# A change to a kernel

A Trainium2 kernel in Tile. Each change is traced through the code before it is run; then its result is given, and at the end why.

## The inputs

From the reference program:

~~~python
D_MODEL = 1024
BATCH = 1
SEQ = 256
DEPTH = 1
GRID_W = 64
CTX_LEN = 256
D_MIX = D_MODEL
GROUP_W = D_MIX // 4
HY_W = GROUP_W
SC_W = GROUP_W
GLA_HEADS = 4
GLA_DV = GROUP_W // GLA_HEADS
GLA_DK = GLA_DV // 2
GLA_QK = GLA_HEADS * GLA_DK
GLA_V = GLA_HEADS * GLA_DV
GLA_RANK = 16
GLA_TAU = 16.0
GDN_HEADS = 4
GDN_DK = GROUP_W // GDN_HEADS
GDN_DV = GDN_DK
GDN_KW = GDN_HEADS * GDN_DK
GDN_VW = GDN_HEADS * GDN_DV
HY_EMB = 33
HY_HID = 64
HY_DECAY_TARGET = 1e-2
HY_FAST_PCT = 0.3
HY_SLOW_PCT = 1.5
CHUNK = 64
N_EXPERTS = 32
TOP_K = 4
D_EXPERT = D_MODEL
SWIGLU_LIMIT = 7.0
SWIGLU_ALPHA = 1.702
LN_EPS = 1e-5
RMS_EPS = 1e-6
L2_EPS = 1e-6
DN_ALPHA = (2 * DEPTH) ** 0.25
DN_BETA = (8 * DEPTH) ** -0.25
HY_COLS = 3 * HY_W
SC_COLS = 3 * SC_W
GLA_COLS = 2 * GLA_QK + 2 * GLA_V + 2 * GLA_RANK
GDN_COLS = 2 * GDN_KW + 2 * GDN_VW + 4 * GDN_HEADS
D_IN = HY_COLS + SC_COLS + GLA_COLS + GDN_COLS
kernel_name = 'hybrid_hyena_conv_gla_gdn_moe_diffusion_trunk'
~~~

The reference program's inputs, by name, type and shape:

~~~text
x: float32 [1, 256, 1024]
c: float32 [1, 1024]
ctx: float32 [1, 256, 1024]
c_ctx: float32 [1024]
w_ada: float32 [1, 1024, 6144]
b_ada: float32 [1, 6144]
w_in: float32 [1, 1024, 3376]
hy_conv_w: float32 [1, 3, 768]
hy_conv_b: float32 [1, 768]
hy_w1: float32 [1, 33, 64]
hy_b1: float32 [1, 64]
hy_w2: float32 [1, 64, 64]
hy_b2: float32 [1, 64]
hy_w3: float32 [1, 64, 64]
hy_b3: float32 [1, 64]
hy_w4: float32 [1, 64, 512]
hy_freq: float32 [1, 3, 64]
hy_d: float32 [1, 256]
sc_conv_w: float32 [1, 3, 256]
gla_w_a: float32 [1, 2, 16, 128]
gla_b_a: float32 [1, 2, 128]
gla_norm_w: float32 [1, 64]
gdn_conv_w: float32 [1, 3, 768]
gdn_a_log: float32 [1, 2, 4]
gdn_dt_bias: float32 [1, 2, 4]
gdn_norm_w: float32 [1, 64]
w_out: float32 [1, 1024, 1024]
ln1_g: float32 [1, 1024]
ln1_b: float32 [1, 1024]
w_router: float32 [1, 1024, 32]
b_router: float32 [1, 32]
w_gate: float32 [1, 32, 1024, 1024]
b_gate: float32 [1, 32, 1024]
w_up: float32 [1, 32, 1024, 1024]
b_up: float32 [1, 32, 1024]
w_down: float32 [1, 32, 1024, 1024]
b_down: float32 [1, 32, 1024]
ln2_g: float32 [1, 1024]
ln2_b: float32 [1, 1024]
~~~

## The kernel

This version passes the check below. Parts that the changes do not touch are left out, as marked.

~~~python
import math
from contextlib import ExitStack
import numpy as np
import concourse.bass as bass
import concourse.tile as tile
from concourse import mybir
from concourse._compat import with_exitstack
F32 = mybir.dt.float32
F32R = mybir.dt.float32r
F16 = mybir.dt.float16
I32 = mybir.dt.int32
U8 = mybir.dt.uint8
AF = mybir.ActivationFunctionType
OP = mybir.AluOpType
AX = mybir.AxisListType
PSUM = bass.MemoryType.PSUM
ET = mybir.EngineType
T = 256
D = 1024
NE = 32
# ... lines 21 to 26 left out
def pack(d):
    off, o, parts = {}, 0, []
# ... lines 29 to 33 left out
def shape_constants():
# ... lines 35 to 40 left out
    gt = (loc[:, None] > loc[None, :]) & same
# ... lines 42 to 48 left out
    sel = np.stack([np.repeat((half == p)[:, None], 64, 1) for p in range(2)], 1).reshape(128, 128)
# ... lines 50 to 72 left out
    for l in range(6):
        b = 1 << l
        pair = (i[:, None] // (2 * b)) == (i[None] // (2 * b))
        up = pair & (i[:, None] % (2 * b) < b) & (i[None] % (2 * b) >= b)
# ... lines 77 to 88 left out
    def fold(x):
        return x.reshape(2, 128, 256).transpose(1, 0, 2)
# ... lines 91 to 103 left out
    dft = np.concatenate([fold(x).reshape(128, -1) for x in (c, s, c.T / 256.0, -s.T / 256.0)], 1)
    return cons, off, cons2, off2, masks, np.ascontiguousarray(flt.astype(np.float32)), np.ascontiguousarray(dft.astype(np.float32))
CONS, COFF, CONS2, COFF2, MASKS, FLT, DFT = shape_constants()
def layouts(inp):
# ... lines 108 to 122 left out
    def conv(w):
        return w.reshape(3, -1, 128).transpose(2, 1, 0).reshape(128, -1)
# ... lines 125 to 131 left out
    vb = {
        'gconv': conv(g['gdn_conv_w'][0]), 'hconv': conv(g['hy_conv_w'][0]), 'hcb': cols(g['hy_conv_b'][0]),
        'sconv': conv(g['sc_conv_w'][0]), 'hyd': cols(g['hy_d'][0]),
# ... lines 135 to 138 left out
    vc = {
        'ln2g': cols(g['ln2_g'][0]), 'ln2b': cols(g['ln2_b'][0]),
        'br': np.broadcast_to(g['b_router'][0][None], (128, 32)),
        'wr': g['w_router'][0].reshape(8, 128, 32).transpose(1, 0, 2).reshape(128, 256),
# ... lines 143 to 146 left out
    B, ob = pack(vb)
    Cc, oc = pack(vc)
    xt = np.stack([g['x'][0].T.reshape(8, 128, T), g['ctx'][0].T.reshape(8, 128, T)], 2)
    arr = {
        'xT': np.ascontiguousarray(xt.transpose(1, 0, 2, 3).reshape(128, 8, 2 * T)),
        'x': np.ascontiguousarray(g['x'][0]),
        'va': A, 'vb': B, 'vc': Cc, 'cons': CONS, 'cons2': CONS2, 'masks': MASKS, 'flt': FLT, 'dft': DFT,
        'rows': np.ascontiguousarray(np.stack([g['ln1_g'][0], g['ln1_b'][0]], 0).reshape(1, 2 * D)),
        'w_ada': g['w_ada'][0], 'w_in': g['w_in'][0], 'w_out': g['w_out'][0],
        'w_gate': g['w_gate'][0], 'w_up': g['w_up'][0], 'w_down': g['w_down'][0], 'b_down': g['b_down'][0],
# ... lines 157 to 159 left out
def trunk(ctx: ExitStack, tc: tile.TileContext, I, out, offs, dbg=None, nexp=NE):
    nc = tc.nc
    V, S_, P_, G_ = nc.vector, nc.scalar, nc.tensor, nc.gpsimd
    oa, ob, oc = offs
    def dump(name, ap):
        if dbg and name in dbg:
            nc.sync.dma_start(dbg[name], ap)
    def width(o):
        return sum(n for _, n in o.values())
    cst = ctx.enter_context(tc.tile_pool(name="cst", bufs=1))
    ringa = ctx.enter_context(tc.tile_pool(name="ringa", bufs=1))
# ... lines 171 to 178 stand in the diff
    def t512(name, dt=F32):
        return tp.tile([128, 512], dt, tag="f2", name=name)
    def t256(name):
        return tp.tile([128, 256], F32, tag="f1", name=name)
    def small(name, n=32):
# ... lines 184 to 195 stand in the diff
    nva = width(oa)
    va, flt = early[:, 0:nva], early[:, nva:nva + 2304]
    load(va, I['va'])
    xT = I['xT'].rearrange("p (g k) t -> g p k t", g=2)
    xus = []
    for i, tag in enumerate(("kvT", "kw")):
        x = fp.tile([128, 4, 512], F32, tag=tag, name=f"xu{i}")
        load(x, xT[i])
        xus.append(x)
    load(flt, I['flt'])
    def A(k):
        o, n = oa[k]
        return va[:, o:o + n]
# ... lines 209 to 217 stand in the diff
    S_.activation(sT, A('c'), AF.Silu)
    mod = cst.tile([128, 6, 8, 2], F32, name="mod")
    bada = cst.tile([128, 48], F32, name="bada")
    V.tensor_copy(bada, A('b_ada'))
    def ada(sec, nv):
        us = load_ada(sec)
# ... lines 224 to 230 stand in the diff
        if sec in (1, 4):
            V.tensor_single_scalar(mod[:, sec, :, 0:nv], mod[:, sec, :, 0:nv], 1.0, op=OP.add)
    ada(0, 2)
    ada(1, 2)
    vb = fp.tile([128, width(ob)], F32, name="vb")
    load(vb, I['vb'])
    cons2 = cst.tile(list(I['cons2'].shape), F32, name="cons2")
    load(cons2, I['cons2'])
    cons = fp.tile(list(I['cons'].shape), F32, name="cons")
    masks = fp.tile(list(I["masks"].shape), U8, name="masks")
# ... lines 241 to 244 left out
    def Cv(k):
        o, n = oc[k]
        return vc[:, o:o + n]
    def C(k):
        if k in COFF2:
            o, n = COFF2[k]
            return cons2[:, o:o + n]
        o, n = COFF[k]
        return cons[:, o:o + n]
    ident = C('ident')
    identr = cst.tile([128, 128], F32R, name="identr")
    V.tensor_copy(identr, ident)
# ... lines 257 to 262 left out
    def sine(dst, ps, lyr):
        a = t256(f"sna{lyr}")[0:64]
        V.tensor_scalar(a, ps[0:64, 0:256], A('hb')[0:64, lyr:lyr + 1], A('hf')[0:64, lyr:lyr + 1], op0=OP.add, op1=OP.mult)
        n = t256(f"snn{lyr}")[0:64]
# ... lines 267 to 271 left out
        S_.activation(dst, a, AF.Sin)
    hid = flt[0:33, 2048:2304]
    for lyr, (wn, kk) in enumerate((('hw1', 33), ('hw2', 64), ('hw3', 64))):
        ps = bank(f"pshy{lyr}")
        P_.matmul(ps[0:64, 0:256], A(wn)[0:kk, :], hid, start=True, stop=True)
        h = t256(f"hid{lyr}")[0:64]
# ... lines 278 to 281 left out
        ps = bank(f"pshk{t}")
# ... lines 283 to 286 left out
    for t in range(2):
        ab = t512(f"habs{t}")
        S_.activation(ab, kfb[:, t], AF.Abs)
        P_.matmul(psl, C('ones'), ab, start=(t == 0), stop=(t == 1))
    l1 = t256("l1")
# ... lines 292 to 295 left out
    G_.tensor_tensor(ks[:, :, 0:256], kfb[:, :, 0:256], kfb[:, :, 256:512], op=OP.add)
    G_.tensor_tensor(ks[:, :, 256:512], kfb[:, :, 256:512], kfb[:, :, 0:256], op=OP.subtract)
    kre = fp.tile([128, 2, 256], F32, tag="kre", name="kre")
    kim = fp.tile([128, 2, 256], F32, tag="kim", name="kim")
    for i, (mat, kdst) in enumerate(((fC, kre), (fS, kim))):
        ps = bank(f"psK{i}")
        for m in range(2):
            for t in range(2):
                P_.matmul(ps[:, m * 256:(m + 1) * 256], mat[:, t, m * 128:(m + 1) * 128], ks[:, t, i * 256:(i + 1) * 256],
                          start=(m == 0 and t == 0), stop=(t == 1), skip_group_check=True)
        V.tensor_tensor(kdst, ps.rearrange("p (m c) -> p m c", m=2), l1.unsqueeze(1).to_broadcast([128, 2, 256]), op=OP.mult)
    xhs = [fp.tile([128, 4, 512], F32R, tag=f"p8{c}", name=f"xh{c}") for c in "ab"]
    xls = [fp.tile([128, 4, 512], F32R, tag=f"p8{c}", name=f"xl{c}") for c in "cd"]
    xh = [xhs[k // 4][:, k % 4] for k in range(8)]
    xl = [xls[k // 4][:, k % 4] for k in range(8)]
    for k in range(8):
        x = xus[k // 4][:, k % 4]
        for s in range(2):
            sl = slice(s * T, (s + 1) * T)
            V.tensor_scalar(x[:, sl], x[:, sl], mod[:, 1, k, s:s + 1], mod[:, 0, k, s:s + 1], op0=OP.mult, op1=OP.add)
        S_.activation(xh[k], x, AF.Copy)
        V.tensor_sub(xl[k], x, xh[k])
# ... lines 318 to 329 stand in the diff
        V.tensor_sub(hl_[:, 1, 0:n], src, hl_[:, 0, 0:n])
        return hl_[:, 0], hl_[:, 1]
    def mm3(ps, ah, al, bh, bl, start, stop):
        P_.matmul(ps, ah, bh, start=start, stop=False, skip_group_check=True)
        P_.matmul(ps, al, bh, start=False, stop=False, skip_group_check=True)
        P_.matmul(ps, ah, bl, start=False, stop=stop, skip_group_check=True)
    def proj_cols(name, u, nch, ntok):
        per = 512 // ntok
# ... lines 338 to 344 stand in the diff
        return dst
# ... lines 346 to 352 stand in the diff
        return dst
    def conv3(dst, src, w, ctx_too, bias=None):
        if bias is None:
            S_.activation(dst, src, AF.Copy, scale=w[:, 1:2])
        else:
            S_.activation(dst, src, AF.Identity, scale=w[:, 1:2], bias=bias)
        regs = [(slice(0, T), 4)] + ([(slice(T, 2 * T), 1)] if ctx_too else [])
        for sl, r in regs:
            d = dst[:, sl].rearrange("p (r t) -> p r t", r=r)
# ... lines 362 to 365 left out
    def rsqrt(dst, src, n, name, mul, eps, post=1.0):
        xe, y, u = small(f"rsx{name}", n), small(f"rsy{name}", n), small(f"rsu{name}", n)
        V.tensor_scalar(xe, src, mul, eps, op0=OP.mult, op1=OP.add)
        S_.activation(y, xe, AF.Ln)
        S_.activation(y, y, AF.Exp, scale=-0.5)
        V.tensor_tensor(u, xe, y, op=OP.mult)
        V.tensor_tensor(u, u, y, op=OP.mult)
        V.tensor_scalar(u, u, -0.5 * post, 1.5 * post, op0=OP.mult, op1=OP.add)
        V.tensor_tensor(dst, y, u, op=OP.mult)
    uA = load_in("uA", [(GDN0 + 256, GDN0 + 768)])
    uB = load_in("uB", [(GLA0 + 128, GLA0 + 512), (GLA0 + 768, GLA0 + 800), (GDN0 + 1024, GDN0 + 1040)])
    load(cons, I['cons'])
    mst = fp.tile(list(I["masks"].shape), I32, tag="hy", name="mst")
    load(mst, I['masks'])
    G_.tensor_copy(masks, mst)
    load(vc, I['vc'])
# ... lines 382 to 385 left out
    for c, ps in enumerate(dA):
        conv3(kvT[:, c], ps, gw[:, 2 + c], True)
        S_.activation(kvT[:, c], kvT[:, c], AF.Silu)
    dB = proj_toks("B", uB, 432, range(4))
    kvs = fp.tile([128, 4, 432], F32, name="kvs")
    for t, ps in enumerate(dB):
        S_.activation(kvs[:, t], ps[:, 0:432], AF.Copy)
    dump('kvs', kvs)
    dC_ = proj_cols("C", uC, 3, 256)
# ... lines 395 to 399 left out
    S_.activation(glq, dC_[2], AF.Copy, scale=32.0 ** -0.5)
    uD = load_in("uD", [(GLA0 + 512, GLA0 + 768), (GDN0 + 768, GDN0 + 1024)])
    dD = proj_toks("D", uD, 512, range(2))
    zr = fp.tile([128, 2, 512], F32, name="zr")
    for t, ps in enumerate(dD):
        S_.activation(zr[:, t], ps, AF.Silu)
    G_.tensor_tensor(zr, zr, Bv('nw').unsqueeze(1).to_broadcast([128, 2, 512]), op=OP.mult)
    yT = yp.tile([128, 8, 256], F32, tag="yT", name="yT")
    uE = load_in("uE", [(SC0, SC0 + 512)])
# ... lines 409 to 415 stand in the diff
    dE = proj_cols("E", uE, 4, 256)
    bgs = fp.tile([128, 4, 256], F32, tag="e4a", name="bgs")
    for c in range(4):
        S_.activation(bgs[:, c], dE[c], AF.Copy)
    dF = proj_cols("F", uF, 4, 256)
    for c in range(2):
        u = t256(f"scu{c}")
        V.tensor_tensor(u, dF[c], bgs[:, 2 + c], op=OP.mult)
        w = t256(f"scw{c}")
        conv3(w, u, sw[:, c], False)
        G_.tensor_tensor(yT[:, 2 + c], w, bgs[:, c], op=OP.mult)
# ... lines 427 to 433 left out
    G_.tensor_tensor(zT, hyu[:, 2:4], hyu[:, 4:6], op=OP.mult)
    ps = bank("pszt")
    for t in range(2):
        for c in range(2):
            P_.transpose(ps[:, t * 256 + c * 128:t * 256 + (c + 1) * 128], zT[:, c, t * 128:(t + 1) * 128], ident)
    S_.activation(zk, ps.rearrange("p (t c) -> p t c", t=2), AF.Copy)
    zf = []
    for i, mat in enumerate((dC, dS)):
        ps = bank(f"psZf{i}")
        for m in range(2):
            for t in range(2):
                P_.matmul(ps[:, m * 256:(m + 1) * 256], mat[:, t, m * 128:(m + 1) * 128], zk[:, t], start=(m == 0 and t == 0), stop=(t == 1), skip_group_check=True)
        zf.append(ps.rearrange("p (m c) -> p m c", m=2))
    def m2(name):
        return t512(name).rearrange("p (m c) -> p m c", m=2)
    yre, ta = m2("yre"), m2("ta")
    V.tensor_tensor(yre, zf[0], kre, op=OP.mult)
    V.tensor_tensor(ta, zf[1], kim, op=OP.mult)
    V.tensor_tensor(yre, yre, ta, op=OP.add)
    yim, tb = m2("yim"), m2("tb")
    V.tensor_tensor(yim, zf[0], kim, op=OP.mult)
    V.tensor_tensor(tb, zf[1], kre, op=OP.mult)
    V.tensor_tensor(yim, yim, tb, op=OP.subtract)
    ps = bank("psyh")
    for c in range(2):
        for m in range(2):
            P_.matmul(ps[:, c * 256:(c + 1) * 256], yre[:, m, c * 128:(c + 1) * 128], dCi[:, m], start=(c == 0 and m == 0), stop=False, skip_group_check=True)
            P_.matmul(ps[:, c * 256:(c + 1) * 256], yim[:, m, c * 128:(c + 1) * 128], dSi[:, m], start=False, stop=(m == 1), skip_group_check=True)
    for c in range(2):
        ya = t256(f"ya{c}")
        V.scalar_tensor_tensor(ya, zT[:, c], Bv('hyd')[:, c:c + 1], ps[:, c * 256:(c + 1) * 256], op0=OP.mult, op1=OP.add)
        G_.tensor_tensor(yT[:, c], ya, hyu[:, c], op=OP.mult)
# ... lines 466 to 471 left out
        for dst, o in ((ga, 416), (gb, 424)):
# ... lines 473 to 475 left out
    S_.activation(t0, t0, AF.Exp, scale=-1.0)
    S_.activation(t0, t0, AF.Ln, bias=1.0)
    V.scalar_tensor_tensor(t0, ga, 0.0, t0, op0=OP.max, op1=OP.add)
    S_.activation(t1, Bv('al'), AF.Exp)
    V.scalar_tensor_tensor(g, t0, -1.0, t1, op0=OP.mult, op1=OP.mult)
    S_.activation(beta, gb, AF.Exp, scale=-1.0)
    V.tensor_single_scalar(beta, beta, 1.0, op=OP.add)
# ... lines 483 to 499 left out
    V.tensor_tensor(bec, nbeta, ecum, op=OP.mult)
# ... lines 501 to 509 left out
        V.tensor_reduce(ss, p8(sq), axis=AX.X, op=OP.add)
        rsqrt(rk, ss, 8, name, 1.0, L2_EPS, post)
        V.tensor_tensor(flat8(dst), p8(ps), rk.unsqueeze(2).to_broadcast([128, 8, 64]), op=OP.mult)
# ... lines 513 to 522 left out
    ps = bank("pstq")
# ... lines 524 to 545 left out
        ps = bank(f"pskT{hp}")
# ... lines 547 to 557 left out
    ps = bank("psqT")
# ... lines 559 to 563 left out
        ps = bank(f"psqeT{d}")
# ... lines 565 to 595 left out
        V.tensor_tensor(p8(gm), m8(strict), sc8(g, s, d), op=OP.mult)
        ps = bank(f"psD{s}{d}")
# ... lines 598 to 601 left out
        G_.tensor_tensor(p8(bm), m8(strict), sc8(nbeta, s, d), op=OP.mult)
        V.tensor_tensor(E, E, bm, op=OP.mult)
# ... lines 604 to 630 left out
    for s, d in groups:
# ... lines 632 to 636 left out
        R = t512(f"R{s}{d}", F16)
        V.tensor_tensor(R, pr, iz, op=OP.add)
# ... lines 639 to 656 left out
        V.tensor_tensor(p8(gm), m8(incl), sc8(g, 0, d), op=OP.mult)
        ps = bank(f"psDT{d}")
# ... lines 659 to 661 left out
        G_.tensor_tensor(p8(E), p8(E), m8(incl), op=OP.mult)
# ... lines 663 to 667 left out
    for s in (1, 0):
        for i in range(4):
            last = s == 0 and i == 3
# ... lines 671 to 751 left out
        ps = bank(f"pssmT{tt}")
# ... lines 753 to 760 left out
        S_.activation(x0, x0, AF.Exp, scale=-1.0)
        S_.activation(x0, x0, AF.Ln, bias=1.0)
        V.scalar_tensor_tensor(gtok[:, tt], pg_[:, 0:256], 0.0, x0, op0=OP.min, op1=OP.subtract)
    gkT = t256("gkT")
    ps = bank("psgkT")
# ... lines 766 to 771 left out
    for d in range(2):
        ps = bank(f"psgE{d}")
# ... lines 774 to 781 left out
        col = 63 if d == 0 else 0
# ... lines 783 to 785 left out
        ps = bank(f"psgr{d}")
# ... lines 787 to 799 left out
    for h in range(4):
        ps = bank(f"psgA{h}")
        hs = slice(32 * h, 32 * h + 32)
        for d in range(2):
            for t in range(2):
                P_.matmul(ps[:, (d * 2 + t) * 128:(d * 2 + t + 1) * 128], gkm[hs, d, t], gqm[hs, d, t, 0], start=True, stop=True, skip_group_check=True)
        for d in range(2):
            V.copy_predicated(gAT[:, h, d], bdm[:, d].unsqueeze(1).to_broadcast([128, 2, 128]), ps[:, d * 256:(d + 1) * 256].rearrange("p (t x) -> p t x", t=2))
    pog = bank("psog")
    for t in range(2):
        for h in range(4):
            for d in range(2):
                P_.matmul(pog[:, t * 256 + h * 64:t * 256 + h * 64 + 64], gAT[:, h, d, t], kvs[:, t, 128 + h * 64:192 + h * 64],
                          start=(t == 0 and h == 0 and d == 0), stop=False, skip_group_check=True)
    for d in range(2):
        ps = bank(f"psgS{d}")
        for t in range(2, 4):
            P_.matmul(ps[:, 0:256], gke[:, d, t], kvs[:, t, 128:384], start=(t == 2), stop=(t == 3))
        cur = fp.tile([128, 256], F32, tag="gS", name=f"gS{d}0", bufs=3)
        V.tensor_tensor(cur, ps[:, 0:256], C('glabd'), op=OP.mult)
        for n in range(4):
            c = n if d == 0 else 3 - n
            t, p = c // 2, c % 2
            ph = slice(p * 64, p * 64 + 64)
            P_.matmul(pog[ph, t * 256:(t + 1) * 256], gqm[:, d, t, 1, ph], cur, start=False, stop=True, skip_group_check=True)
# ... lines 825 to 828 left out
            nxt = fp.tile([128, 256], F32, tag="gS", name=f"gS{d}{n + 1}", bufs=3)
            V.scalar_tensor_tensor(nxt, cur, glast[:, d, t, p:p + 1], pu[:, 0:256], op0=OP.mult, op1=OP.add)
            G_.tensor_tensor(nxt, nxt, C('glabd'), op=OP.mult)
            cur = nxt
    ogl = fp.tile([128, 2, 4, 64], F32, tag="kre", name="ogl")
    S_.activation(ogl, pog.rearrange("p (t h e) -> p t h e", t=2, h=4), AF.Copy)
    ada(2, 1)
    ada(4, 1)
    ada(3, 1)
    for w, o in enumerate((ogl.rearrange("p t h e -> p t (h e)"), ogd.rearrange("p t h a e -> p t (h a e)"))):
        sq = t512(f"sqo{w}")
        S_.activation(sq.rearrange("p (t x) -> p t x", t=2), o, AF.Square)
        ss, rr = small(f"sso{w}", 8), small(f"rro{w}", 8)
        V.tensor_reduce(ss, p8(sq), axis=AX.X, op=OP.add)
        rsqrt(rr, ss, 8, f"o{w}", 1.0 / 64.0, RMS_EPS)
        o3 = o.rearrange("p t (h e) -> p (t h) e", e=64)
        V.tensor_tensor(o3, o3, rr.unsqueeze(2).to_broadcast([128, 8, 64]), op=OP.mult)
        V.tensor_tensor(o, o, zr[:, :, w * 256:(w + 1) * 256], op=OP.mult)
        ps = bank(f"psyT{w}")
        for c in range(2):
            for t in range(2):
                P_.transpose(ps[:, c * 256 + t * 128:c * 256 + (t + 1) * 128], o[:, t, c * 128:(c + 1) * 128], ident)
        S_.activation(yT[:, 4 + 2 * w:6 + 2 * w], ps.rearrange("p (c t) -> p c t", c=2), AF.Copy)
# ... lines 852 to 869 stand in the diff
                P_.matmul(ps[:, c * 128:(c + 1) * 128], col[:, 4 * n + c:4 * n + c + 1].to_broadcast([128, 128]), ident, start=True, stop=True, skip_group_check=True)
            S_.activation(dst[:, n * 512:(n + 1) * 512], ps, AF.Copy)
    xres = late.tile([128, 2, D], F32, name="xres")
    hl = late.tile([128, 2, D], F32, name="hl")
    load(xres, I['x'].rearrange("(t p) d -> p t d", p=128))
    rows = lp.tile([128, 2, D], F32, name="rows")
    load(rows, I['rows'].to_broadcast([128, 2 * D]).rearrange("p (a d) -> p a d", a=2))
    g1row = lp.tile([128, D], F32, name="g1row")
    sgain = lp.tile([128, D], F32, name="sgain")
    sbias = lp.tile([128, D], F32, name="sbias")
    row_of(g1row, mod[:, 2, :, 0])
    row_of(sgain, mod[:, 4, :, 0])
    row_of(hl[:, 0], mod[:, 3, :, 0])
    G_.tensor_tensor(sbias, rows[:, 1], sgain, op=OP.mult)
    G_.tensor_tensor(sbias, sbias, hl[:, 0], op=OP.add)
    G_.tensor_tensor(sgain, rows[:, 0], sgain, op=OP.mult)
    po = [[bank(f"po{t}{n}") for n in range(2)] for t in range(2)]
    korder = [2, 3, 0, 1, 4, 5, 6, 7]
    for k in korder:
        yy = st.tile([128, 2, 512], F32R, tag="hl", name=f"yy{k}")
        yh, yl = yy[:, 0, 0:256], yy[:, 1, 0:256]
# ... lines 891 to 897 stand in the diff
    def normalise(buf, name):
        bs = small(f"bs{name}", 12)
        for n in range(2):
            V.bn_stats(bs[:, 6 * n:6 * n + 6], buf[:, n * 512:(n + 1) * 512])
        mv, rs = small(f"mv{name}", 2), small(f"rsd{name}", 1)
        V.bn_aggr(mv, bs)
        rsqrt(rs, mv[:, 1:2], 1, name, 1.0, LN_EPS)
        V.tensor_scalar(buf, buf, mv[:, 0:1], rs, op0=OP.subtract, op1=OP.mult)
    for t in range(2):
        for n in range(2):
            ns = slice(n * 512, (n + 1) * 512)
            w = t512(f"gy{t}{n}")
            V.tensor_tensor(w, po[t][n], g1row[:, ns], op=OP.mult)
            V.scalar_tensor_tensor(xres[:, t, ns], xres[:, t, ns], ALPHA, w, op0=OP.mult, op1=OP.add)
    for t in range(2):
        normalise(xres[:, t], f"a{t}")
# ... lines 914 to 935 stand in the diff
    dump('lg', lg)
    for t in range(2):
        top, eqm, pre, rem, den = small(f"top{t}", 8), small(f"eqm{t}"), small(f"pre{t}"), small(f"rem{t}", 2), small(f"den{t}", 1)
        V.max(top, lg[:, t])
        V.tensor_scalar(sel[:, t], lg[:, t], top[:, 3:4], None, op0=OP.is_gt)
        V.tensor_scalar(eqm, lg[:, t], top[:, 3:4], None, op0=OP.is_equal)
        V.tensor_reduce(rem[:, 0:1], sel[:, t], axis=AX.X, op=OP.add)
        V.tensor_scalar(rem[:, 0:1], rem[:, 0:1], -1.0, 4.0, op0=OP.mult, op1=OP.add)
        V.tensor_tensor_scan(pre, C('ones')[:, 0:NE], eqm, 0.0, OP.mult, OP.add)
        V.scalar_tensor_tensor(eqm, pre, rem[:, 0:1], eqm, op0=OP.is_le, op1=OP.mult)
        V.tensor_tensor(sel[:, t], sel[:, t], eqm, op=OP.add)
        V.tensor_single_scalar(rem[:, 1:2], top[:, 0:1], -1.0, op=OP.mult)
        S_.activation(cw[:, t], lg[:, t], AF.Exp, bias=rem[:, 1:2])
        V.tensor_tensor(cw[:, t], cw[:, t], sel[:, t], op=OP.mult)
        V.tensor_reduce(den, cw[:, t], axis=AX.X, op=OP.add)
# ... lines 951 to 954 left out
    P_.matmul(prk[:, 0:NE], C('ups'), sel[:, 0], start=True, stop=True, skip_group_check=True)
    P_.matmul(prk[:, NE:2 * NE], C('ups'), sel[:, 1], start=True, stop=False, skip_group_check=True)
    P_.matmul(prk[:, NE:2 * NE], C('ones'), sel[:, 0], start=False, stop=True, skip_group_check=True)
    pct = bank("pct")
    for t in range(2):
        P_.matmul(pct[0:1, 0:NE], C('ones')[:, 0:1], sel[:, t], start=(t == 0), stop=(t == 1))
    V.tensor_copy(cnt, pct[0:1, 0:NE])
    V.scalar_tensor_tensor(rank, prk[:, 0:2 * NE].rearrange("p (t e) -> p t e", t=2), 1.0, sel, op0=OP.add, op1=OP.mult)
    V.tensor_single_scalar(rank, rank, -1.0, op=OP.add)
    dump('rank', rank)
    bd = lp.tile([NE, D], F32, name="bd")
    load(bd, I['b_down'])
    acc = yp.tile([128, 2, D], F32, tag="yT", name="acc")
    ps = bank("pscwT")
    for t in range(2):
        P_.transpose(ps[0:NE, t * 128:(t + 1) * 128], cw[:, t], ident)
    cwT = lp.tile([NE, 256], F32, name="cwT")
    V.tensor_copy(cwT, ps[0:NE, 0:256])
    for t in range(2):
        for n in range(2):
            ps = bank(f"psbd{t}{n}")
            P_.matmul(ps, cwT[:, t * 128:(t + 1) * 128], bd[:, n * 512:(n + 1) * 512], start=True, stop=True)
            S_.activation(acc[:, t, n * 512:(n + 1) * 512], ps, AF.Copy)
    for t in range(2):
        G_.tensor_tensor(xres[:, t], xres[:, t], rows[:, 0], op=OP.mult)
# ... lines 980 to 1071 stand in the diff
    arrays, offs = layouts(inputs)
    nc = bacc.Bacc("TRN2", target_bir_lowering=False, num_devices=1)
    feed, aps = {}, {}
    for name, a in arrays.items():
        a = np.ascontiguousarray(a)
        feed[f"in_{name}"] = a
        aps[name] = nc.dram_tensor(f"in_{name}", a.shape, mybir.dt.from_np(a.dtype), kind="ExternalInput").ap()
    o = nc.dram_tensor("out_0", (T, D), F32, kind="ExternalOutput").ap()
# ... lines 1080 to 1082 left out
    return np.asarray(r.results[0]["out_0"]).reshape(1, T, D)
~~~

## The check

Each version is built for the chip and then run in the instruction-level simulator with its race detector on. The run must end, and the outputs must be finite and agree with the reference within bounds. A version can fail by a data race, a semaphore race, a deadlock, NaN or inf, wrong values, a read of memory that it has not written, or a refusal by the build. The simulator fills memory that was never written with NaN and refuses most reads of bytes that still belong to an earlier tile. Tile gives a tile its slot at its first write; tiles of one tag take their slots in the order in which the code first writes them, while other ready work may be reordered; a deadlock over slots is found when the kernel is built.

## Change 1, to the kernel above

~~~diff
--- before.py
+++ after.py
@@ -171,8 +171,8 @@
     yp = ctx.enter_context(tc.tile_pool(name="yp", bufs=1))
     st = ctx.enter_context(tc.tile_pool(name="st", bufs=3))
     tp = ctx.enter_context(tc.tile_pool(name="tp", bufs=4))
-    psum = ctx.enter_context(tc.tile_pool(name="psum", bufs=8, space=PSUM))
-    front = ExitStack()
+    front, pfront = ExitStack(), ExitStack()
+    psum = pfront.enter_context(tc.tile_pool(name="psum", bufs=8, space=PSUM))
     fp = front.enter_context(tc.tile_pool(name="fp", bufs=1))
     def bank(name):
         return psum.tile([128, 512], F32, tag="b", name=name)
@@ -184,12 +184,12 @@
         return tp.tile([128, 32], F32, tag="sm", name=name, bufs=12)[:, 0:n]
     def p8(ap):
         return ap.rearrange("p (x e) -> p x e", e=64)
-    slots = [(ringa, "r0"), (ringa, "r1")]
+    slots = [(ringa, f"r{i}") for i in range(4)]
     nunit = [0]
     def unit(name):
         pool, tag = slots[nunit[0] % len(slots)]
         nunit[0] += 1
-        return pool.tile([128, 4096], F32, tag=tag, name=name)
+        return pool.tile([128, 2048], F32, tag=tag, name=name)
     def load(dst, src):
         nc.sync.dma_start(dst, src)
     early = fp.tile([128, 3136], F32, tag="early", name="early_in")
@@ -209,9 +209,9 @@
     w_ada = I['w_ada'].rearrange("(k p) f -> p k f", p=128)
     def load_ada(sec):
         us = []
-        for h in range(2):
-            u = unit(f"ada{sec}_{h}").rearrange("p (k f) -> p k f", k=4)
-            load(u, w_ada[:, 4 * h:4 * h + 4, sec * D:(sec + 1) * D])
+        for h in range(4):
+            u = unit(f"ada{sec}_{h}").rearrange("p (k f) -> p k f", k=2)
+            load(u, w_ada[:, 2 * h:2 * h + 2, sec * D:(sec + 1) * D])
             us.append(u)
         return us
     sT = cst.tile([128, 16], F32, name="sT")
@@ -224,7 +224,7 @@
         ps = bank(f"psada{sec}")
         for k in range(8):
             for c in range(8):
-                P_.matmul(ps[:, 2 * c:2 * c + nv], us[k // 4][:, k % 4, c * 128:(c + 1) * 128], sT[:, 2 * k:2 * k + nv],
+                P_.matmul(ps[:, 2 * c:2 * c + nv], us[k // 2][:, k % 2, c * 128:(c + 1) * 128], sT[:, 2 * k:2 * k + nv],
                           start=(k == 0 and c == 0), stop=(k == 7), skip_group_check=True)
         pv = ps[:, 0:16].rearrange("p (c v) -> p c v", v=2)[:, :, 0:nv]
         V.tensor_tensor(mod[:, sec, :, 0:nv], pv, bada[:, 8 * sec:8 * sec + 8].unsqueeze(2).to_broadcast([128, 8, nv]), op=OP.add)
@@ -318,12 +318,15 @@
     w_in = I['w_in'].rearrange("(k p) f -> p k f", p=128)
     def load_in(name, pieces):
         n = sum(b - a for a, b in pieces)
-        u = unit(name)[:, 0:8 * n].rearrange("p (k f) -> p k f", k=8)
-        o = 0
-        for a, b in pieces:
-            load(u[:, :, o:o + b - a], w_in[:, :, a:b])
-            o += b - a
-        return u
+        us = []
+        for h in range(2):
+            u = unit(f"{name}{h}")[:, 0:4 * n].rearrange("p (k f) -> p k f", k=4)
+            o = 0
+            for a, b in pieces:
+                load(u[:, :, o:o + b - a], w_in[:, 4 * h:4 * h + 4, a:b])
+                o += b - a
+            us += [u[:, k] for k in range(4)]
+        return us
     def split(src, n, name):
         hl_ = st.tile([128, 2, 512], F32R, tag="hl", name=f"hl{name}")
         S_.activation(hl_[:, 0, 0:n], src, AF.Copy)
@@ -338,7 +341,7 @@
         banks = [bank(f"pp_{name}{i}") for i in range((nch + per - 1) // per)]
         dst = [banks[c // per][:, (c % per) * ntok:(c % per + 1) * ntok] for c in range(nch)]
         for k in range(8):
-            hi, lo = split(u[:, k, 0:nch * 128], nch * 128, f"{name}{k}")
+            hi, lo = split(u[k][:, 0:nch * 128], nch * 128, f"{name}{k}")
             for c in range(nch):
                 cs = slice(c * 128, (c + 1) * 128)
                 mm3(dst[c], hi[:, cs], lo[:, cs], xh[k][:, 0:ntok], xl[k][:, 0:ntok], k == 0 and c % per == 0, k == 7)
@@ -346,7 +349,7 @@
     def proj_toks(name, u, n, tiles):
         dst = [bank(f"pt_{name}{t}") for t in tiles]
         for k in range(8):
-            hi, lo = split(u[:, k, 0:n], n, f"{name}{k}")
+            hi, lo = split(u[k][:, 0:n], n, f"{name}{k}")
             for d, t in zip(dst, tiles):
                 ts = slice(t * 128, (t + 1) * 128)
                 mm3(d[:, 0:n], xh[k][:, ts], xl[k][:, ts], hi[:, 0:n], lo[:, 0:n], k == 0, k == 7)
@@ -409,7 +412,7 @@
     uF = load_in("uF", [(SC0 + 512, SC0 + 768), (HY0, HY0 + 256)])
     uG = load_in("uG", [(HY0 + 256, HY0 + 768)])
     dft = unit("dft")
-    load(dft[:, 0:2048], I['dft'])
+    load(dft, I['dft'])
     dC, dS, dCi, dSi = (d3(dft, i) for i in range(4))
     sw = Bv('sconv').rearrange("p (c w) -> p c w", w=3)
     hw = Bv('hconv').rearrange("p (c w) -> p c w", w=3)
@@ -852,18 +855,18 @@
     dump('yT', yT)
     w_out = I['w_out'].rearrange("(k p) f -> p k f", p=128)
     uO = []
-    for h in range(2):
-        u = unit(f"wout{h}").rearrange("p (k f) -> p k f", k=4)
-        load(u, w_out[:, 4 * h:4 * h + 4])
+    for h in range(4):
+        u = unit(f"wout{h}").rearrange("p (k f) -> p k f", k=2)
+        load(u, w_out[:, 2 * h:2 * h + 2])
         uO.append(u)
     front.close()
     late = ctx.enter_context(tc.tile_pool(name="late", bufs=1))
     ringb = ctx.enter_context(tc.tile_pool(name="ringb", bufs=1))
     ln = ExitStack()
     lp = ln.enter_context(tc.tile_pool(name="lp", bufs=1))
-    slots[:] = [(ringb, f"r{i}") for i in range(2, 7)] + slots
+    slots[:] = [(ringb, f"r{i}") for i in range(4, 12)] + slots
     nunit[0] = 0
-    def row_of(dst, col):
+    def row_of(dst, col, bank=bank):
         for n in range(2):
             ps = bank("psrow")
             for c in range(4):
@@ -891,7 +894,7 @@
         S_.activation(yh, yT[:, k], AF.Copy)
         V.tensor_sub(yl, yT[:, k], yh)
         for n in range(2):
-            hi, lo = split(uO[k // 4][:, k % 4, n * 512:(n + 1) * 512], 512, f"o{k}{n}")
+            hi, lo = split(uO[k // 2][:, k % 2, n * 512:(n + 1) * 512], 512, f"o{k}{n}")
             for t in range(2):
                 ts = slice(t * 128, (t + 1) * 128)
                 mm3(po[t][n], yh[:, ts], yl[:, ts], hi, lo, k == korder[0], k == korder[-1])
@@ -914,22 +917,21 @@
         V.tensor_tensor(hl[:, t], xres[:, t], sgain, op=OP.mult)
         V.tensor_tensor(hl[:, t], hl[:, t], sbias, op=OP.add)
     dump('hl', hl)
-    hlT = lp.tile([128, 8, 256], F32, name="hlT")
+    hlT = [st.tile([128, 4, 256], F32, tag="hl", name=f"hlT{i}") for i in range(2)]
     for k2 in range(4):
         ps = bank(f"pshlT{k2}")
         for i in range(2):
             for t in range(2):
                 P_.transpose(ps[:, i * 256 + t * 128:i * 256 + (t + 1) * 128], hl[:, t, (2 * k2 + i) * 128:(2 * k2 + i + 1) * 128], ident)
-        S_.activation(hlT[:, 2 * k2:2 * k2 + 2], ps.rearrange("p (k t) -> p k t", k=2), AF.Copy)
+        S_.activation(hlT[k2 // 2][:, 2 * k2 % 4:2 * k2 % 4 + 2], ps.rearrange("p (k t) -> p k t", k=2), AF.Copy)
     psr = bank("psr")
     wr = Cv('wr').rearrange("p (k e) -> p k e", e=NE)
     for t in range(2):
         for k in range(8):
-            P_.matmul(psr[:, t * NE:(t + 1) * NE], hlT[:, k, t * 128:(t + 1) * 128], wr[:, k], start=(t == 0 and k == 0), stop=(k == 7), skip_group_check=True)
+            P_.matmul(psr[:, t * NE:(t + 1) * NE], hlT[k // 4][:, k % 4, t * 128:(t + 1) * 128], wr[:, k], start=(t == 0 and k == 0), stop=(k == 7), skip_group_check=True)
     cw = cst.tile([128, 2, NE], F32, name="cw")
     rank = cst.tile([128, 2, NE], F32, name="rank")
     cnt = cst.tile([1, NE], I32, name="cnt")
-    lg, sel = small("lg0"), small("sel0")
     lg = lp.tile([128, 2, NE], F32, name="lg")
     sel = lp.tile([128, 2, NE], F32, name="sel")
     V.tensor_tensor(lg, psr[:, 0:2 * NE].rearrange("p (t e) -> p t e", t=2), Cv('br').unsqueeze(1).to_broadcast([128, 2, NE]), op=OP.add)
@@ -980,92 +982,243 @@
         G_.tensor_tensor(xres[:, t], xres[:, t], rows[:, 1], op=OP.add)
         G_.tensor_single_scalar(xres[:, t], xres[:, t], ALPHA, op=OP.mult)
     ln.close()
-    ringc = ctx.enter_context(tc.tile_pool(name="ringc", bufs=1))
-    extra = [(ringc, f"r{i}") for i in range(7, 9)]
+    pfront.close()
+    ep = ctx.enter_context(tc.tile_pool(name="ep", bufs=1))
+    psm = ExitStack()
+    pm = psm.enter_context(tc.tile_pool(name="pm", bufs=2, space=PSUM))
     bgv = Cv('bg').rearrange("p (c e) -> p c e", e=NE)
     buv = Cv('bu').rearrange("p (c e) -> p c e", e=NE)
-    def expert_block(e, b, us):
-        tg = f"{e}_{b}"
-        Sm = t256(f"Sm{tg}").rearrange("p (t a s) -> p t a s", t=2, a=2)
+    eye2 = ep.tile([128, 64], F32, name="eye2")
+    V.tensor_tensor(eye2, ident[:, 0:64], ident[:, 64:128], op=OP.add)
+    def pbank(tag, name):
+        return pm.tile([128, 512], F32, tag=tag, name=name)
+    def c8(ap):
+        return ap.rearrange("p (c s) -> p c s", c=8)
+    R = [unit(f"ring{i}") for i in range(12)]
+    HI = [ep.tile([128, 2048], F32R, name=f"HI{i}") for i in range(4)]
+    X = [ep.tile([128, 8, 128], F32R, name=f"X{i}") for i in range(2)]
+    ST = [ep.tile([128, 256], F32R, name=f"ST{i}") for i in range(2)]
+    Yh, Yl = (ep.tile([128, D], F32R, name=n) for n in ("Yh", "Yl"))
+    pD = [pm.tile([128, 512], F32, tag=f"d{n}", name=f"pD{n}", bufs=1) for n in range(2)]
+    def fetch(e, i):
+        if e < nexp:
+            wv = I[('w_gate', 'w_up', 'w_down')[i // 4]][e].rearrange("(k p) f -> p k f", p=128)
+            load(R[i].rearrange("p (k f) -> p k f", k=2), wv[:, i % 4 * 2:i % 4 * 2 + 2])
+    def hilo(i, eng):
+        hi, u = HI[i % 4], R[i]
+        S_.activation(hi, u, AF.Copy)
+        eng.tensor_sub(u.bitcast(F32R), u, hi)
+    def onehot(dst, e, lo, n):
         for t in range(2):
-            V.tensor_scalar(Sm[:, t], C('iota')[:, 64 * b:64 * b + 64].unsqueeze(1).to_broadcast([128, 2, 64]), rank[:, t, e:e + 1], None, op0=OP.is_equal)
-        px = bank(f"px{tg}")
+            for d in dst:
+                V.tensor_scalar(d[t], C('iota')[:, lo:lo + n], rank[:, t, e:e + 1], None, op0=OP.is_equal)
+    def to_slots(Sm, ST, name):
+        ps = pbank("s", f"pst{name}")
+        for t in range(2):
+            P_.transpose(ps[:, t * 128:(t + 1) * 128], Sm[:, t], ident)
+        S_.activation(ST, ps[:, 0:256], AF.Copy)
+    def gather(e):
+        Sm = t256(f"Sm{e}").rearrange("p (t s) -> p t s", t=2)
+        onehot([[Sm[:, t, 0:64] for t in range(2)], [Sm[:, t, 64:128] for t in range(2)]], e, 0, 64)
+        px = pbank("s", f"px{e}")
         for k in range(8):
             for t in range(2):
-                P_.matmul(px[:, k * 64:k * 64 + 64], hl[:, t, k * 128:(k + 1) * 128], Sm[:, t, 0], start=(k == 0 and t == 0), stop=(t == 1), skip_group_check=True)
-        xe = t512(f"xe{tg}")
-        S_.activation(xe, px, AF.Copy)
-        pst = bank(f"pst{tg}")
-        for t in range(2):
-            P_.transpose(pst[:, t * 128:(t + 1) * 128], Sm[:, t].rearrange("p a s -> p (a s)"), ident)
-        ST = tp.tile([128, 256], F32R, tag="ST", name=f"ST{tg}", bufs=2)
-        S_.activation(ST, pst[:, 0:256], AF.Copy)
-        def mat(u2, rhs, name):
-            ps = bank(f"{name}{tg}")
-            for k in range(8):
-                for c in range(8):
-                    P_.matmul(ps[:, c * 64:c * 64 + 64], u2[k // 4][:, k % 4, c * 128:(c + 1) * 128], rhs[:, k * 64:k * 64 + 64], start=(k == 0 and c == 0), stop=(k == 7), skip_group_check=True)
-            return ps
-        pG = mat(us[0:2], xe, "pG")
-        gt = t512(f"gt{tg}")
-        V.tensor_tensor(p8(gt), p8(pG), bgv[:, :, e:e + 1].to_broadcast([128, 8, 64]), op=OP.add)
-        V.tensor_single_scalar(gt, gt, 7.0, op=OP.min)
-        sg = t512(f"sg{tg}")
-        S_.activation(sg, gt, AF.Sigmoid, scale=1.702)
-        V.tensor_tensor(gt, gt, sg, op=OP.mult)
-        pU = mat(us[2:4], xe, "pU")
-        h = t512(f"h{tg}")
-        V.tensor_tensor(p8(h), p8(pU), buv[:, :, e:e + 1].to_broadcast([128, 8, 64]), op=OP.add)
-        V.tensor_scalar(h, h, 7.0, -7.0, op0=OP.min, op1=OP.max)
-        V.scalar_tensor_tensor(h, h, 1.0, gt, op0=OP.add, op1=OP.mult)
-        pY = mat(us[4:6], h, "pY")
-        Yr = st.tile([128, 8, 128], F32R, tag="hl", name=f"Yr{tg}")
-        S_.activation(Yr[:, :, 0:64], p8(pY), AF.Copy)
-        V.tensor_sub(Yr[:, :, 64:128], p8(pY), Yr[:, :, 0:64])
-        Yt = st.tile([128, D], F32R, tag="hl", name=f"Yt{tg}")
-        for n in range(2):
-            ps = bank(f"pyt{tg}{n}")
-            for c in range(4):
-                P_.matmul(ps[:, c * 128:(c + 1) * 128], Yr[:, 4 * n + c], identr, start=True, stop=True, skip_group_check=True)
-            S_.activation(Yt[:, n * 512:(n + 1) * 512], ps, AF.Copy)
+                P_.matmul(px[:, k * 64:k * 64 + 64], hl[:, t, k * 128:(k + 1) * 128], Sm[:, t, 0:64], start=(k == 0 and t == 0), stop=(t == 1), skip_group_check=True)
+        x = X[e % 2]
+        S_.activation(x[:, :, 0:64], c8(px), AF.Copy)
+        V.tensor_sub(x[:, :, 64:128], c8(px), x[:, :, 0:64])
+        to_slots(Sm, ST[e % 2], str(e))
+    def scatter(e, st_, tg):
         for n in range(2):
             ns = slice(n * 512, (n + 1) * 512)
             for t in range(2):
-                ps = bank(f"psc{tg}{n}{t}")
-                P_.matmul(ps, ST[:, t * 128:(t + 1) * 128], Yt[:, ns], start=True, stop=True)
+                ps = pbank("s", f"psc{tg}{n}{t}")
+                P_.matmul(ps, st_[:, t * 128:(t + 1) * 128], Yh[:, ns], start=True, stop=False)
+                P_.matmul(ps, st_[:, t * 128:(t + 1) * 128], Yl[:, ns], start=False, stop=True)
                 V.scalar_tensor_tensor(acc[:, t, ns], ps, cw[:, t, e:e + 1], acc[:, t, ns], op0=OP.mult, op1=OP.add)
-    engs = [ET.PE, ET.Activation, ET.DVE]
+    def split_y(pD):
+        for n in range(2):
+            ns = slice(n * 512, (n + 1) * 512)
+            S_.activation(Yh[:, ns], pD[n], AF.Copy)
+            V.tensor_sub(Yl[:, ns], pD[n], Yh[:, ns])
+    def swiglu_gate(g, e, n, tg):
+        gt, sg = t512(f"gt{tg}")[:, 0:8 * n], t512(f"sg{tg}")[:, 0:8 * n]
+        V.tensor_tensor(c8(gt), g, bgv[:, :, e:e + 1].to_broadcast([128, 8, n]), op=OP.add)
+        V.tensor_single_scalar(gt, gt, 7.0, op=OP.min)
+        S_.activation(sg, gt, AF.Sigmoid, scale=1.702)
+        V.tensor_tensor(gt, gt, sg, op=OP.mult)
+        return gt
+    def swiglu_up(u, gt, e, n, tg):
+        h = t512(f"h{tg}")[:, 0:8 * n]
+        V.tensor_tensor(c8(h), u, buv[:, :, e:e + 1].to_broadcast([128, 8, n]), op=OP.add)
+        V.tensor_scalar(h, h, 7.0, -7.0, op0=OP.min, op1=OP.max)
+        V.scalar_tensor_tensor(h, h, 1.0, gt, op0=OP.add, op1=OP.mult)
+        return h
+    def expert_64(e, before, fill):
+        def moving(S2, i0, i, ps):
+            hi, lo = HI[i % 4], R[i].bitcast(F32R)
+            for kk in range(2):
+                k = 2 * (i - i0) + kk
+                for n in range(2):
+                    for w in (hi, lo):
+                        P_.matmul(ps[n], S2[:, k], w[:, kk * 1024 + n * 512:kk * 1024 + (n + 1) * 512],
+                                  start=(k == 0 and w is hi), stop=(k == 7 and w is lo), skip_group_check=True)
+            fetch(e + 1, i)
+        def evac(ps, name):
+            s = ep.tile([128, D], F32, tag="gu", name=f"{name}{e}", bufs=2)
+            for n in range(2):
+                S_.activation(s[:, n * 512:(n + 1) * 512], ps[n], AF.Copy)
+            return s
+        def fold(s, tag, name):
+            ps = pbank(tag, f"{name}{e}")
+            for c in range(8):
+                P_.matmul(ps[:, c * 64:c * 64 + 64], s[:, c * 128:(c + 1) * 128], eye2, start=True, stop=True, skip_group_check=True)
+            return ps
+        def conv(i):
+            hilo(i, V)
+        x = X[e % 2]
+        pG = [pbank("g", f"pG{e}{n}") for n in range(2)]
+        moving(x, 0, 0, pG)
+        moving(x, 0, 1, pG)
+        before()
+        for i in (2, 3):
+            conv(i)
+            moving(x, 0, i, pG)
+        conv(4)
+        conv(5)
+        sG = evac(pG, "sG")
+        pU = [pbank("u", f"pU{e}{n}") for n in range(2)]
+        moving(x, 4, 4, pU)
+        fG = fold(sG, "s", "fG")
+        moving(x, 4, 5, pU)
+        conv(6)
+        moving(x, 4, 6, pU)
+        gt = swiglu_gate(c8(fG), e, 64, f"{e}")
+        conv(7)
+        moving(x, 4, 7, pU)
+        conv(8)
+        sU = evac(pU, "sU")
+        fU = fold(sU, "g", "fU")
+        conv(9)
+        fill()
+        h = swiglu_up(c8(fU), gt, e, 64, f"{e}")
+        H = st.tile([128, 8, 128], F32R, tag="hl", name=f"H{e}")
+        S_.activation(H[:, :, 0:64], c8(h), AF.Copy)
+        V.tensor_sub(H[:, :, 64:128], c8(h), H[:, :, 0:64])
+        moving(H, 8, 8, pD)
+        moving(H, 8, 9, pD)
+        for i in (10, 11):
+            conv(i)
+            moving(H, 8, i, pD)
+    def expert_any(e, before, fill, halves):
+        for i in range(2):
+            V.tensor_tensor(R[i], R[i], HI[i].bitcast(F32), op=OP.add)
+        XB, HB = (HI[i].bitcast(F32).rearrange("p (j k s) -> p j k s", j=2, k=8) for i in (2, 3))
+        STs = [ST[e % 2]] + [ep.tile([128, 256], F32R, tag="STB", name=f"STB{e}", bufs=1)] * (halves - 1)
+        before()
+        for j in range(halves):
+            Sm = t256(f"SmB{e}{j}").rearrange("p (t s) -> p t s", t=2)
+            onehot([[Sm[:, t] for t in range(2)]], e, 128 * j, 128)
+            for k2 in range(2):
+                px = pbank("s", f"pxB{e}{j}{k2}")
+                for k in range(4):
+                    for t in range(2):
+                        P_.matmul(px[:, k * 128:k * 128 + 128], hl[:, t, (4 * k2 + k) * 128:(4 * k2 + k + 1) * 128], Sm[:, t], start=(k == 0 and t == 0), stop=(t == 1), skip_group_check=True)
+                S_.activation(XB[:, j, 4 * k2:4 * k2 + 4], px.rearrange("p (k s) -> p k s", k=4), AF.Copy)
+            to_slots(Sm, STs[j], f"B{e}{j}")
+        def mat(i0, name):
+            ps = [[pbank("gu"[j], f"{name}{e}{j}{n}{halves}") for n in range(2)] for j in range(halves)]
+            for k in range(8):
+                for c in range(8):
+                    for j in range(halves):
+                        P_.matmul(ps[j][c // 4][:, c % 4 * 128:(c % 4 + 1) * 128], R[i0 + k // 2][:, k % 2 * 1024 + c * 128:k % 2 * 1024 + (c + 1) * 128], XB[:, j, k],
+                                  start=(k == 0 and c % 4 == 0), stop=(k == 7), skip_group_check=True)
+                if k % 2:
+                    fetch(e + 1, i0 + k // 2)
+            return ps
+        def bias(v, c0):
+            return v[:, c0:c0 + 4, e:e + 1].to_broadcast([128, 4, 128])
+        def c4(ap):
+            return ap.rearrange("p (c s) -> p c s", c=4)
+        ps = mat(0, "pGB")
+        for j in range(halves):
+            for n in range(2):
+                gt = HB[:, j, 4 * n:4 * n + 4]
+                sg = c4(t512(f"sgB{e}{j}{n}"))
+                V.tensor_tensor(gt, c4(ps[j][n]), bias(bgv, 4 * n), op=OP.add)
+                V.tensor_single_scalar(gt, gt, 7.0, op=OP.min)
+                S_.activation(sg, gt, AF.Sigmoid, scale=1.702)
+                V.tensor_tensor(gt, gt, sg, op=OP.mult)
+        ps = mat(4, "pUB")
+        fill()
+        for j in range(halves):
+            for n in range(2):
+                gt = HB[:, j, 4 * n:4 * n + 4]
+                up = c4(t512(f"upB{e}{j}{n}"))
+                V.tensor_tensor(up, c4(ps[j][n]), bias(buv, 4 * n), op=OP.add)
+                V.tensor_scalar(up, up, 7.0, -7.0, op0=OP.min, op1=OP.max)
+                V.scalar_tensor_tensor(gt, up, 1.0, gt, op0=OP.add, op1=OP.mult)
+        dst = [pD, [pbank("g", f"pDB{e}{n}") for n in range(2)] if halves == 2 else None]
+        for k in range(8):
+            for j in range(halves):
+                for n in range(2):
+                    P_.matmul(dst[j][n], HB[:, j, k], R[8 + k // 2][:, k % 2 * 1024 + n * 512:k % 2 * 1024 + (n + 1) * 512], start=(k == 0), stop=(k == 7), skip_group_check=True)
+            if k % 2:
+                fetch(e + 1, 8 + k // 2)
+        if halves == 2:
+            split_y(dst[1])
+            scatter(e, STs[1], f"B{e}")
+    def lead(e):
+        if e < nexp:
+            for i in range(2):
+                hilo(i, G_)
+    engs = [ET.PE, ET.Activation, ET.DVE, ET.Pool, ET.SP]
     with tc.manual_schedule():
+        for i in range(12):
+            fetch(0, i)
+        gather(0)
+        lead(0)
         for e in range(nexp):
-            us = []
-            for nm in ('w_gate', 'w_up', 'w_down'):
-                wv = I[nm][e].rearrange("(k p) f -> p k f", p=128)
-                for h in range(2):
-                    if extra and nunit[0] == len(slots):
-                        slots.extend(extra)
-                        extra = []
-                    u = unit(f"{nm}{e}_{h}").rearrange("p (k f) -> p k f", k=4)
-                    load(u, wv[:, 4 * h:4 * h + 4])
-                    us.append(u)
+            def before():
+                if e:
+                    split_y(pD)
+                    scatter(e - 1, ST[1 - e % 2], str(e))
+            def fill():
+                if e + 1 < nexp:
+                    gather(e + 1)
             val = nc.values_load_multi_w_load_instructions(cnt[0:1, e:e + 1], engines=engs, min_val=0, max_val=T,
                                                            skip_runtime_bounds_check_because="a count of at most 256 tokens")[1][0]
-            expert_block(e, 0, us)
-            for b in range(1, 4):
-                with tc.If(val > 64 * b):
-                    expert_block(e, b, us)
-            if e == nexp - 2:
-                ada(5, 1)
-        tail = unit("tail").rearrange("p (a d) -> p a d", d=D)
-        row_of(tail[:, 0], mod[:, 5, :, 0])
-        row_of(tail[:, 1], Cv('ln2g'))
-        row_of(tail[:, 2], Cv('ln2b'))
+            with tc.If(val < 65) as few:
+                expert_64(e, before, fill)
+                lead(e + 1)
+            with few.Else():
+                with tc.If(val < 129) as some:
+                    expert_any(e, before, fill, 1)
+                    lead(e + 1)
+                with some.Else():
+                    expert_any(e, before, fill, 2)
+                    lead(e + 1)
+        split_y(pD)
+        scatter(nexp - 1, ST[(nexp - 1) % 2], "last")
+        us = load_ada(5)
+        pa = pbank("g", "psada5")
+        for k in range(8):
+            for c in range(8):
+                P_.matmul(pa[:, c:c + 1], us[k // 2][:, k % 2, c * 128:(c + 1) * 128], sT[:, 2 * k:2 * k + 1],
+                          start=(k == 0 and c == 0), stop=(k == 7), skip_group_check=True)
+        V.tensor_tensor(mod[:, 5, :, 0], pa[:, 0:8], bada[:, 40:48], op=OP.add)
+        rows2 = [ep.tile([128, D], F32, tag="gu", name=f"row{i}", bufs=2) for i in range(2)]
+        rows2.append(st.tile([128, D], F32, tag="hl", name="row2"))
+        for i, col in enumerate((mod[:, 5, :, 0], Cv('ln2g'), Cv('ln2b'))):
+            row_of(rows2[i], col, lambda nm: pbank("u", nm))
         for t in range(2):
-            V.tensor_tensor(acc[:, t], acc[:, t], tail[:, 0], op=OP.mult)
+            V.tensor_tensor(acc[:, t], acc[:, t], rows2[0], op=OP.mult)
             V.tensor_tensor(acc[:, t], acc[:, t], xres[:, t], op=OP.add)
             normalise(acc[:, t], f"f{t}")
-            V.tensor_tensor(acc[:, t], acc[:, t], tail[:, 1], op=OP.mult)
-            V.tensor_tensor(acc[:, t], acc[:, t], tail[:, 2], op=OP.add)
+            V.tensor_tensor(acc[:, t], acc[:, t], rows2[1], op=OP.mult)
+            V.tensor_tensor(acc[:, t], acc[:, t], rows2[2], op=OP.add)
             load(out[t * 128:(t + 1) * 128], acc[:, t])
+    psm.close()
 def kernel(**inputs):
     import concourse.bacc as bacc
     from concourse.bass_utils import run_bass_kernel_spmd
~~~

### Trace

1. The hunks, in order.
   - `psum` moves to `pfront`.
   - Ring units halve to [128,2048], with `ringa` tags r0..r3.
   - `load_ada`/`ada` use four units with k=2. `load_in` uses two units and returns a list of eight k slices, which both `proj_*` index by `u[k]`. `dft` fills one unit.
   - `w_out` takes four units. `ringb` gets tags r4..r11. `row_of` gains a `bank` argument.
   - `hlT` moves to two `st` tiles of tag "hl". Two unused `small` tiles go.
   - The expert phase is rewritten. It adds pool `ep` (eye2, HI, X, ST, Yh/Yl, "gu", "STB"), PSUM pool `pm` (g, u, s, d0, d1), a persistent `R[0..11]`, three runtime branches, and a tail with `rows2`.

2. Front ring indices. `load_ada` h=0 holds k rows 0,1 and h=3 holds 6,7. The read `us[k // 2][:, k % 2, ...]` gives k=0 → (0,0), k=5 → (2,1), k=7 → (3,1). For `load_in`, the widest n is 512, so 4·512 = 2048 elements fill a unit exactly. `uB` has 384+32+16 = 432, or 1728 elements. k=4 comes from unit 1 row 0, loaded from `w_in[:, 4:8]`. The `dft` load was 2048 wide and still is. The indices agree.

3. `hlT`: can two live tiles plus neighbours exceed three "hl" slots? Each is 4·256·4 = 4096 B, equal to [2,512] F32R. k2=0,1 write tile 0 at 0:2 and 2:4, and k2=2,3 write tile 1. The reader uses `hlT[k // 4][:, k % 4]`. The preceding "hl" users (`yy`, split `o..`) end before the transposes in program order, so two of three slots suffice.

4. PSUM banks in `pm`: g 2, u 2, s 2, d0 1 and d1 1 make 8 banks of 2 KiB. `pfront.close()` precedes `pm`, and later banks come from `pm`. The tail's `row_of` passes `lambda nm: pbank("u", nm)`, so the old `bank` closure is not called after the close.

5. Accumulation bits. `pD[n]` runs `start` at k=0, w hi, and `stop` at k=7, w lo. Each pD owns a bank. The `fold` matmuls all use `start=True` and none accumulates later, so clearing the bank's bits loses no sum; the Trainium skill's PSUM page says the clear touches bits and not data. `px` starts only on k=0, t=0, and later columns find clear bits and overwrite. Closed.

6. Ring of weights. `hilo` writes `HI[i % 4]`, then overwrites R[i] with the low part. Tiles 0,1 are split by `lead` before expert e. In `expert_64`, conv(4) writes HI[0] after `moving(x,0,0,pG)` in text, and conv(8) reuses HI[0] after moving 4. Middle trip: `moving(...,5)` reads HI[1] and R[5], then `fetch(e+1,5)` refills R[5]. These are tile accesses that Tile orders. At e=31, `fetch` and `lead(32)` do nothing.

7. Does `expert_any` meet weights already split? Its first lines add HI[i] back to R[i] for i=0,1, which restores them. R[2..11] are still raw. HI[2], HI[3] become XB and HB: 2·8·128 = 2048 elements. With halves=1 only j=0 is written and only j=0 is read. The range val<129 is covered by one half of 128, and else by two, 256 slots. Numerically sound.

8. Branch values. `engs` names all five engines, so SP (fetch) and Pool (lead) hold `val`. `cnt` is written by `V.tensor_copy` before the loop. `before()` reads pD from the previous expert, and pD is rewritten only after that in text. ST alternates by e%2: `scatter(e-1)` reads ST[1-e%2] before `gather(e+1)` rewrites it in `fill`. No stale slot index here.

9. Engine legality. `G_.tensor_sub` in `lead` touches SBUF only. `V.tensor_sub(x[...], c8(px), x[...])` has one PSUM input. The `eye2` add takes both inputs from SBUF at partition 0. The DMAs in `fetch` target SBUF. No operand in a wrong memory appears.

10. Space in the expert phase, because `ep` is large while `ringa` and `ringb` stay open. Bytes per partition:
   - ringa 4·8192 = 32768; ringb 8·8192 = 65536; sum 98304.
   - late: xres 8192 + hl 8192 = 16384; sum 114688.
   - yp tag "yT": 8192; sum 122880.
   - st "hl": 3·4096 = 12288; sum 135168.
   - tp: f2 4·2048 = 8192, f1 4·1024 = 4096, sm 12·128 = 1536; sum 148992.
   - ep: eye2 256, HI 4·8192 = 32768, X 2·4096 = 8192, ST 2·1024 = 2048, Yh/Yl 8192, gu 2·4096 = 8192, STB 1024; total 60672; sum 209664.

11. What is left for constants? The Trainium skill's SBUF page gives 224 KiB active less 16 KiB of DMA scratch, about 208 KiB = 212992 B. That leaves 3328 B. Still held: sT 64, mod 384, bada 192, identr 512, cw 256, rank 256, cnt 128, or 1792 B. `Cv` still reads br 32, wr 256, bg and bu (8·32 each), ln2g and ln2b (8 each): 816 columns, 3264 B. `C` is read after `front.close()` for ident 128, iota up to 256, ones 128 and ups 128: 640 columns, 2560 B in `cons2`. The constants need at least 7616 B.

12. Total: 209664 + 7616 = 217280 B, which is 4288 B over 212992. Can anything counted be dead? `R` holds all twelve ring tags, xres is read in the tail, hl is read by `gather`, acc is the accumulator, and the st and tp tags are used in the loop or the tail. `lp` and `fp` are already closed and not counted. Cross-check on the older version: rings 9·16384 = 147456, late 16384, yp 8192, st 12288, tp 13824 + ST 2048, constants 7616 give 207808 B, which fits. The lines declaring `vc` are left out, but its use in the loop shows it is live.

13. Weighing. Indexing, banks, hazards and numerics close on the printed lines; the riskiest new access is the in-place low part in R, whose raw values the restoring add brings back in `expert_any`. The space sum is static, independent of schedule, and would be met before any run. The expected outcome is a refusal when pool `ep` is placed, with doubt only over the exact usable bytes.

Verdict before the run: the build refuses it (chance of passing: 35 in 100).

### Result

The version was refused by the build.

~~~text
ValueError: Not enough space for pool "ep" with 59.25 kb per partition, max_allocated=0 in MemoryType.SB. There was 54.90625 kb per partition left
  Pool allocated at kernel.py:986
  line 1234, in kernel: trunk(tc, aps, o, offs)
~~~

## Why change 1 failed

Another version passed the same check. Against the failing version (the hunks that bear on the fault; 6 others are left out):

~~~diff
--- before.py
+++ after.py
@@ -864,7 +864,7 @@
     ringb = ctx.enter_context(tc.tile_pool(name="ringb", bufs=1))
     ln = ExitStack()
     lp = ln.enter_context(tc.tile_pool(name="lp", bufs=1))
-    slots[:] = [(ringb, f"r{i}") for i in range(4, 12)] + slots
+    slots[:] = [(ringb, f"r{i}") for i in range(4, 8)] + slots
     nunit[0] = 0
     def row_of(dst, col, bank=bank):
         for n in range(2):
@@ -994,20 +994,31 @@
         return pm.tile([128, 512], F32, tag=tag, name=name)
     def c8(ap):
         return ap.rearrange("p (c s) -> p c s", c=8)
-    R = [unit(f"ring{i}") for i in range(12)]
-    HI = [ep.tile([128, 2048], F32R, name=f"HI{i}") for i in range(4)]
+    R = [unit(f"ring{i}") for i in range(len(slots))]
+    lead_parts = [[ep.tile([128, 2048], F32R, name=f"{n}{i}") for n in ("HI", "LO")] for i in range(2)]
+    parts = {}
     X = [ep.tile([128, 8, 128], F32R, name=f"X{i}") for i in range(2)]
     ST = [ep.tile([128, 256], F32R, name=f"ST{i}") for i in range(2)]
-    Yh, Yl = (ep.tile([128, D], F32R, name=n) for n in ("Yh", "Yl"))
+    Yh, Yl, Hf = (st.tile([128, D], F32R, tag="hl", name=n) for n in ("Yh", "Yl", "Hf"))
+    H = Hf.rearrange("p (k s) -> p k s", k=8)
     pD = [pm.tile([128, 512], F32, tag=f"d{n}", name=f"pD{n}", bufs=1) for n in range(2)]
-    def fetch(e, i):
+    def raw(e, i):
+        return R[(12 * e + i) % len(R)]
+    def fetch(u):
+        e, i = divmod(u, 12)
         if e < nexp:
             wv = I[('w_gate', 'w_up', 'w_down')[i // 4]][e].rearrange("(k p) f -> p k f", p=128)
-            load(R[i].rearrange("p (k f) -> p k f", k=2), wv[:, i % 4 * 2:i % 4 * 2 + 2])
-    def hilo(i, eng):
-        hi, u = HI[i % 4], R[i]
-        S_.activation(hi, u, AF.Copy)
-        eng.tensor_sub(u.bitcast(F32R), u, hi)
+            load(raw(e, i).rearrange("p (k f) -> p k f", k=2), wv[:, i % 4 * 2:i % 4 * 2 + 2])
+    def next_fetch(e, i):
+        fetch(12 * e + i + len(R))
+    def hilo(e, i, eng):
+        if i % 4 < 2:
+            parts[i] = lead_parts[i % 4]
+        else:
+            parts[i] = [ep.tile([128, 2048], F32R, tag="cv", name=f"{n}{e}_{i}", bufs=4) for n in ("HI", "LO")]
+        hi, lo = parts[i]
+        S_.activation(hi, raw(e, i), AF.Copy)
+        eng.tensor_sub(lo, raw(e, i), hi)
     def onehot(dst, e, lo, n):
         for t in range(2):
             for d in dst:
~~~

Pool `ep` needs more bytes per partition than are left when it is opened. Its tiles come to 256 (`eye2`) + 32768 (four `HI`) + 8192 (`X`) + 2048 (`ST`) + 8192 (`Yh`, `Yl`) + 8192 (tag "gu") + 1024 (tag "STB") = 60672 B, which is the message's 59.25 kb. The message leaves 54.90625 kb = 56224 B, so the pool is 4448 B short. What holds the space is mainly the twelve 8192 B ring units, 98304 B, eight of them from `[(ringb, f"r{i}") for i in range(4, 12)]` and four from `ringa`, open beside `late`, `st`, `tp`, `yp` and the constants.

The repair's `range(4, 8)` returns four units, 32768 B, so 88992 B would be left. Its own `ep` grows to 85248 B: the four lead tiles and four "cv" buffers take 65536 B, while `Yh` and `Yl` move to the existing three "hl" slots of `st`. If the hunks left out change no other tile of `ep` and no other pool, it fits with 3744 B over. That cures the shortage, and the unit indexing through `raw(e, i)` follows from having eight units for twelve loads.

The deciding rule, that a pool must fit in what is left, is in the message; the roughly 208 KiB budget is the skill's SBUF page.

On a chip. The build refuses this version, so no program exists and nothing reaches a chip.

The trace in hindsight. Steps 10 to 12 decided it. Recounted, the 60672 B for `ep` equals the message's 59.25 kb exactly, and the shortage of 4288 B is 160 B under the message's 4448 B. That gap lies in space held before `ep`, taken against the 208 KiB budget. 

The width of `vc` rested on a left-out declaration; step 11 used only the columns read in the printed code, as a lower bound, and the result settles that doubt. Steps 2 to 9, on indices, slots, banks, the in-place low part in R and the runtime branches, do not bear on this result: the build refused the version first.

To carry over. When a rewrite adds a pool while earlier rings stay open, add every live pool in bytes, with `bufs` times tile size per tag, against the SBUF page's usable bytes. Here the new pool matched to the byte and the shortage was only about 4 KiB.
